# A change to a kernel

A Trainium2 kernel in Tile. Each change is traced through the code before it is run; then its result is given, and at the end why.

## The reference

~~~python
import numpy as np
import jax
import jax.numpy as jnp
from jax import lax
D_MODEL = 1024
BATCH = 1
SEQ = 1024
DEPTH = 2
HEAD_DIM = 64
N_MIXERS = 2
A_Q_HEADS = 16
A_KV_HEADS = 4
A_HALF_WINDOW = 128
B_GROUPS = ((128, 1), (512, 4), (2048, 16))
B_Q_HEADS = 8
B_KV_HEADS = 2
D_FF = -(-8 * D_MODEL // (3 * 256)) * 256
A_QKV = (A_Q_HEADS + 2 * A_KV_HEADS) * HEAD_DIM
B_QKV = len(B_GROUPS) * (B_Q_HEADS + 2 * B_KV_HEADS) * HEAD_DIM
A_OUT = A_Q_HEADS * HEAD_DIM
B_OUT = B_Q_HEADS * HEAD_DIM
N_A_LAYERS = (DEPTH + 1) // 2
N_B_LAYERS = DEPTH // 2
RMS_EPS = 1e-6
NEG = -1e30
kernel_name = "hybrid_window_dilated_alibi_encoder"
def rmsnorm(x, g):
    xf = x.astype(jnp.float32)
    y = xf * lax.rsqrt(jnp.mean(xf * xf, axis=-1, keepdims=True) + RMS_EPS)
    return (y * g.astype(jnp.float32)).astype(x.dtype)
def alibi_slopes(n):
    return jnp.asarray(2.0 ** (-8.0 * np.arange(1, n + 1) / n), dtype=jnp.float32)
def banded_attention(q, k, v, half_window, slopes, dist_scale, sink=None):
    n, L, hkv, g, dh = q.shape
    blk = half_window
    nb = -(-L // blk)
    lp = nb * blk
    qb = jnp.pad(q, ((0, 0), (0, lp - L), (0, 0), (0, 0), (0, 0))).reshape(n, nb, blk, hkv, g, dh)
    pad_kv = ((0, 0), (blk, lp - L + blk), (0, 0), (0, 0))
    kb = jnp.pad(k, pad_kv).reshape(n, nb + 2, blk, hkv, dh)
    vb = jnp.pad(v, pad_kv).reshape(n, nb + 2, blk, hkv, dh)
    kw = jnp.concatenate([kb[:, :-2], kb[:, 1:-1], kb[:, 2:]], axis=2)
    vw = jnp.concatenate([vb[:, :-2], vb[:, 1:-1], vb[:, 2:]], axis=2)
    rel = jnp.arange(3 * blk)[None, :] - blk - jnp.arange(blk)[:, None]
    kpos = jnp.arange(nb)[:, None] * blk - blk + jnp.arange(3 * blk)[None, :]
    mask = (jnp.abs(rel) <= half_window)[None] & ((kpos >= 0) & (kpos < L))[:, None, :]
    dist = (dist_scale * jnp.abs(rel)).astype(jnp.float32)
    bias = -slopes.astype(jnp.float32)[:, :, None, None] * dist
    s = jnp.einsum('nbqhgd,nbkhd->nbhgqk', qb, kw,
                   preferred_element_type=jnp.float32) * (dh ** -0.5) + bias
    s = jnp.where(mask[None, :, None, None], s, NEG)
    m = s.max(axis=-1)
    if sink is not None:
        sk = sink.astype(jnp.float32)[:, :, None]
        m = jnp.maximum(m, sk)
    p = jnp.exp(s - m[..., None])
    l = p.sum(axis=-1)
    if sink is not None:
        l = l + jnp.exp(sk - m)
    o = jnp.einsum('nbhgqk,nbkhd->nbqhgd', p, vw.astype(jnp.float32))
    o = o / jnp.moveaxis(l, -1, 2)[..., None]
    lse = jnp.moveaxis(m + jnp.log(l), -1, 2)
    o = o.reshape(n, lp, hkv, g, dh)[:, :L].astype(q.dtype)
    lse = lse.reshape(n, lp, hkv, g)[:, :L]
    return o, lse
def to_strided(t, dil):
    b, s = t.shape[:2]
    rest = t.shape[2:]
    t = t.reshape(b, s // dil, dil, *rest)
    return jnp.moveaxis(t, 2, 1).reshape(b * dil, s // dil, *rest)
def from_strided(t, b, dil):
    l = t.shape[1]
    rest = t.shape[2:]
    t = t.reshape(b, dil, l, *rest)
    return jnp.moveaxis(t, 1, 2).reshape(b, l * dil, *rest)
def windowed_gqa(h, w_in, w_out, sink):
    b, s, _ = h.shape
    gq = A_Q_HEADS // A_KV_HEADS
    dq, dk = A_Q_HEADS * HEAD_DIM, A_KV_HEADS * HEAD_DIM
    qkv = h @ w_in
    q = qkv[..., :dq].reshape(b, s, A_KV_HEADS, gq, HEAD_DIM)
    k = qkv[..., dq:dq + dk].reshape(b, s, A_KV_HEADS, HEAD_DIM)
    v = qkv[..., dq + dk:].reshape(b, s, A_KV_HEADS, HEAD_DIM)
    slopes = alibi_slopes(A_Q_HEADS).reshape(A_KV_HEADS, gq)
    o, _ = banded_attention(q, k, v, A_HALF_WINDOW, slopes, 1, sink.reshape(A_KV_HEADS, gq))
    return o.reshape(b, s, A_OUT) @ w_out
def dilated_attention(h, w_in, w_out):
    b, s, _ = h.shape
    ng = len(B_GROUPS)
    gq = B_Q_HEADS // B_KV_HEADS
    dq, dk = ng * B_Q_HEADS * HEAD_DIM, ng * B_KV_HEADS * HEAD_DIM
    qkv = h @ w_in
    q = qkv[..., :dq].reshape(b, s, ng, B_KV_HEADS, gq, HEAD_DIM)
    k = qkv[..., dq:dq + dk].reshape(b, s, ng, B_KV_HEADS, HEAD_DIM)
    v = qkv[..., dq + dk:].reshape(b, s, ng, B_KV_HEADS, HEAD_DIM)
    slopes = alibi_slopes(ng * B_Q_HEADS).reshape(ng, B_KV_HEADS, gq)
    outs, lses = [], []
    for gi, (window, dil) in enumerate(B_GROUPS):
        half = window // (2 * dil)
        o, lse = banded_attention(to_strided(q[:, :, gi], dil), to_strided(k[:, :, gi], dil),
                                  to_strided(v[:, :, gi], dil), half, slopes[gi], dil)
        outs.append(from_strided(o, b, dil))
        lses.append(from_strided(lse, b, dil))
    alpha = jax.nn.softmax(jnp.stack(lses), axis=0)
    o = jnp.einsum('nbshg,nbshgd->bshgd', alpha,
                   jnp.stack(outs).astype(jnp.float32)).astype(h.dtype)
    return o.reshape(b, s, B_OUT) @ w_out
def swiglu(h, w_in, w_out):
    gu = h @ w_in
    gate, up = jnp.split(gu, 2, axis=-1)
    return (jax.nn.silu(gate) * up) @ w_out
def setup_inputs(seed: int = 0) -> dict:
    key = jax.random.key(seed)
    ks = jax.random.split(key, 16)
    D = D_MODEL
    nrm = lambda k, shape, scale: jax.random.normal(k, shape, jnp.float32) * scale
    return {
        "x": nrm(ks[0], (BATCH, SEQ, D), 1.0),
        "c": nrm(ks[1], (BATCH, D), 1.0),
        "ada_w": nrm(ks[2], (DEPTH, D, 6 * D), 0.5 * D ** -0.5),
        "ada_b": nrm(ks[3], (DEPTH, 6 * D), 0.1),
        "norm_mix": 1.0 + nrm(ks[4], (DEPTH, D), 0.05),
        "norm_ffn": 1.0 + nrm(ks[5], (DEPTH, D), 0.05),
        "ffn_w_in": nrm(ks[6], (DEPTH, D, 2 * D_FF), D ** -0.5),
        "ffn_w_out": nrm(ks[7], (DEPTH, D_FF, D), D_FF ** -0.5),
        "a_w_in": nrm(ks[8], (N_A_LAYERS, D, A_QKV), D ** -0.5),
        "a_w_out": nrm(ks[9], (N_A_LAYERS, A_OUT, D), A_OUT ** -0.5),
        "a_sink": nrm(ks[10], (N_A_LAYERS, A_Q_HEADS), 0.5),
        "b_w_in": nrm(ks[11], (N_B_LAYERS, D, B_QKV), D ** -0.5),
        "b_w_out": nrm(ks[12], (N_B_LAYERS, B_OUT, D), B_OUT ** -0.5),
        "final_norm": 1.0 + nrm(ks[13], (D,), 0.05),
    }
def reference(x, c, ada_w, ada_b, norm_mix, norm_ffn, ffn_w_in, ffn_w_out,
              a_w_in, a_w_out, a_sink, b_w_in, b_w_out, final_norm):
    cond = jax.nn.silu(c)
    for i in range(DEPTH):
        mod = (cond @ ada_w[i] + ada_b[i])[:, None, :]
        sh1, sc1, g1, sh2, sc2, g2 = jnp.split(mod, 6, axis=-1)
        h = rmsnorm(x, norm_mix[i]) * (1 + sc1) + sh1
        j = i // N_MIXERS
        if i % N_MIXERS == 0:
            y = windowed_gqa(h, a_w_in[j], a_w_out[j], a_sink[j])
        else:
            y = dilated_attention(h, b_w_in[j], b_w_out[j])
        x = x + g1 * y
        h = rmsnorm(x, norm_ffn[i]) * (1 + sc2) + sh2
        x = x + g2 * swiglu(h, ffn_w_in[i], ffn_w_out[i])
    return rmsnorm(x, final_norm)
_drawn_inputs = setup_inputs
def setup_inputs(seed=0):
    import zlib
    import numpy as np
    out = dict(_drawn_inputs(seed))
    spreads = {}
    factors = {'norm_mix': 5.23, 'a_sink': 64.0}
    for name, (base, spread) in spreads.items():
        noise = np.random.default_rng([zlib.crc32(name.encode()), seed]).standard_normal(out[name].shape)
        drawn = base * np.exp(spread * noise) if base else spread * noise
        out[name] = jnp.asarray(drawn.astype(out[name].dtype))
    for name, factor in factors.items():
        out[name] = (out[name] * factor).astype(out[name].dtype)
    return out
~~~

## The kernel

This version passes the check below. Parts that the changes do not touch are left out, as marked.

~~~python
from collections import deque
from contextlib import ExitStack
import concourse.bass as bass
import concourse.tile as tile
from concourse import mybir
F = mybir.dt.float32
R = mybir.dt.float32r
I32 = mybir.dt.int32
AF = mybir.ActivationFunctionType
ALU = mybir.AluOpType
AX = mybir.AxisListType
P = 128
D = 1024
KT = D // P
T = 1024
HT = 512
# ... lines 17 to 23 left out
DIST = {"a": (0, 384), 0: (384, 256), 1: (640, 384), 2: (1024, 128)}
DIST_W = 1152
V_NM, V_NF, V_FN, V_C, V_AB = 0, 16, 32, 40, 48
# ... lines 27 to 38 stand in the diff
FFN_T2, FFN_SQ = 3, 2
LATER = (0, 0, 200, 0)
WAITS = (0, 2, 2, 1)
FIRST_D = tuple((d, 1) for d in range(8))
N_MAX = max(n for _, n in FIRST_D)
def f32(ap):
    return ap.bitcast(F)
def halves(t):
    return slice(t * HT, (t + 1) * HT)
def head_rows(par):
    return slice(64 * par, 64 * par + 64), slice(64 - 64 * par, 128 - 64 * par)
def run(steps):
    for _ in steps:
        pass
class Trunk:
# ... lines 54 to 62 stand in the diff
        return self.tc.tile_pool(name=name, bufs=1, space=bass.MemoryType.PSUM, reuse_waits="tile")
    def setup(self):
        nc, ctx, a = self.nc, self.ctx, self.a
# ... lines 66 to 72 stand in the diff
        c = self.const
        self.cst = c.tile([P, C_W], F, name="cst")
        self.vec = c.tile([P, V_W], F, name="vec")
        self.ones = c.tile([P, P], F, name="ones")
        self.cond = c.tile([P, KT], F, name="cond")
        self.mod = c.tile([P, 2, 48], F, name="mod")
# ... lines 79 to 81 left out
        nc.sync.dma_start(self.vec, a["vec"])
        nc.vector.memset(self.ones, 1.0)
        nc.scalar.activation(self.cond, self.vec[:, V_C:V_C + KT], AF.Silu)
# ... lines 85 to 89 left out
    def ada_columns(self, layer, acc, tr, pool, cols):
        nc = self.nc
        n = acc.shape[1] // P
        nc.vector.transpose(tr, acc)
        red = pool.tile([P, 4 * n], F, name="ada_r", tag="ada_r", bufs=2)
        nc.vector.tensor_reduce(red, tr.rearrange("p (b j) -> p b j", j=32), axis=AX.X, op=ALU.add)
        yield
        ps = self.norm_bank()
# ... lines 98 to 100 left out
        bias = self.vec[:, V_AB + 48 * layer:V_AB + 48 * layer + 48]
        nc.vector.tensor_tensor(self.mod[:, layer, cols], ps[:, 0:n], bias[:, cols], op=ALU.add)
    def ada_gain(self, layer, j, k0, k1):
# ... lines 104 to 114 stand in the diff
                s = self.cond[:, k:k + 1]
                if k == 0:
                    nc.vector.tensor_scalar(acc, w, s, None, op0=ALU.mult)
                else:
                    nc.vector.scalar_tensor_tensor(acc, w, s, acc, op0=ALU.mult, op1=ALU.add)
                if k == ADA_LATE:
                    run(rest)
                yield
            rest = self.ada_end(layer, c, acc, pool, bufs)
            next(rest)
# ... lines 125 to 137 stand in the diff
        raw = pool.tile([P, D], F, name="raw", tag="raw", bufs=n)
        self.nc.sync.dma_start(raw, src)
        self.split_w(w, raw)
        return w
    def fetch(self):
        key = self.plan.popleft()
# ... lines 144 to 146 left out
        self.ready.append((key, self.load_w(src, pool.tile([P, 2, D], R, name="w", tag="w", bufs=n))))
    def weight(self, *key):
        while len(self.ready) < len(self.wslots) and self.plan:
            self.fetch()
        got, w = self.ready.popleft()
        assert got == key, (got, key)
        return w
    def new_ssq(self, pool):
        return pool.tile([P, HT], F, name="ssq", tag="ssq", bufs=1)
# ... lines 156 to 164 left out
    def rms(self, ssq, pool, last=False, eng=None):
        nc = self.nc
        ps = self.norm_bank()
        for j in range(4):
            nc.tensor.matmul(ps[:, j:j + 1], lhsT=ssq[:, j * P:(j + 1) * P], rhs=self.ones[:, 0:1], start=True, stop=True)
        st = self.main.tile([P, 3, 4], F, name="st", tag="nst", bufs=2)
        v, y, t = st[:, 0], st[:, 1], st[:, 2]
        nc.scalar.activation(v, ps[:, 0:4], AF.Copy, bias=EPS, scale=1.0 / D)
        e = eng or nc.gpsimd
        e.tensor_scalar(y.bitcast(I32), v.bitcast(I32), -0.5, float(0x5F3759DF), op0=ALU.mult, op1=ALU.add)
        for _ in range(3):
            e.tensor_tensor(t, y, y, op=ALU.mult)
            if eng is nc.vector:
                e.scalar_tensor_tensor(t, t, -0.5, v, op0=ALU.mult, op1=ALU.mult)
                e.scalar_tensor_tensor(y, t, 1.5, y, op0=ALU.add, op1=ALU.mult)
            else:
                e.tensor_tensor(t, t, v, op=ALU.mult)
                e.tensor_scalar(t, t, -0.5, 1.5, op0=ALU.mult, op1=ALU.add)
                e.tensor_tensor(y, y, t, op=ALU.mult)
        dg = pool.tile([P, HT], F, name="dg", tag="t2", bufs=self.t2)
        for j in range(4):
            dj = dg[:, j * P:(j + 1) * P]
            if last:
                nc.scalar.activation(dj, self.ident, AF.Copy, scale=y[:, j:j + 1])
            else:
                nc.vector.tensor_scalar(dj, self.ident, y[:, j:j + 1], None, op0=ALU.mult)
        rb = self.norm_bank()
        nc.tensor.matmul(rb, lhsT=self.ones, rhs=dg, start=True, stop=True)
        return rb
    def htile(self, shape, dtype=R):
        return self.main.tile([P] + shape, dtype, name="h", tag="h", bufs=8)
    def modulate(self, x, k, rb, layer, j, pool, h):
        nc = self.nc
        sh = self.mod[:, layer, 24 * j + k:24 * j + k + 1]
        t = pool.tile([P, HT], F, name="ht", tag="t2", bufs=self.t2)
        nc.vector.scalar_tensor_tensor(t, x, self.gain[:, layer, j, k:k + 1], rb, op0=ALU.mult, op1=ALU.mult)
        nc.scalar.activation(h[0], t, AF.Identity, bias=sh)
        nc.vector.scalar_tensor_tensor(h[1], t, sh, f32(h[0]), op0=ALU.add, op1=ALU.subtract)
    def new_h(self):
        out = []
        for _ in range(KT // 2):
            h = self.htile([2, 2, HT])
            out += [(h[:, 0, 0], h[:, 0, 1]), (h[:, 1, 0], h[:, 1, 1])]
        return out
    def norm_half(self, xs, ssq, layer, j, pool, later=0):
        rb = self.rms(ssq, pool)
        h = self.new_h()
        with self.tc.high_priority(offset=-later):
            for k in range(KT):
                self.modulate(xs[k], k, rb, layer, j, pool, h[k])
        return h
    def acc3(self, ps, w, x, first, last):
        mm = self.nc.tensor.matmul
        mm(ps, lhsT=w[0], rhs=x[0], start=first, stop=False)
        mm(ps, lhsT=w[0], rhs=x[1], start=False, stop=False)
        mm(ps, lhsT=w[1], rhs=x[0], start=False, stop=last)
    def project_steps(self, ps, w, h, n=KT):
        wv = w.rearrange("p s (k f) -> p s k f", f=P)
        for k in range(n):
            if k:
                yield
# ... lines 226 to 233 stand in the diff
        got = None
        gens = deque(g for g in (second, first) if g is not None)
        n = 0
        while gens:
            g = gens.popleft()
            try:
                next(g)
                gens.append(g)
            except StopIteration as e:
                if g is first:
                    got = e.value
# ... lines 245 to 247 left out
        return got
    def tick(self, at):
        u0, n0 = self.due[0]
        for u, n in self.due[1:]:
# ... lines 252 to 254 left out
            u0, n0 = u, n
        while self.fill and self.made < n0 - 1e-6:
            self.fill_step()
# ... lines 258 to 265 stand in the diff
                self.fill.popleft()
    def project_rows(self, ps, w, h, c):
        ws = [(v[:, 0, k], v[:, 1, k]) for v in w for k in range(v.shape[2])]
        for k in range(KT):
            self.acc3(ps, (h[k][0][:, c], h[k][1][:, c]), ws[k], k == 0, k == KT - 1)
    def residual(self, x, ps, layer, c, d):
        self.nc.vector.scalar_tensor_tensor(x, ps, self.mod[:, layer, c * 8 + d:c * 8 + d + 1], x, op0=ALU.mult, op1=ALU.add)
    def ffn_begin(self, layer, name, n_act, order):
        self.layer, self.n_act = layer, n_act
        self.fes = ExitStack()
        pools = {n: self.fes.enter_context(self.sb(n + "_" + name)) for n in order.split()}
        self.pool, praw, self.pact, self.pact2, self.paux, px0, self.pwo, px1 = (pools[n] for n in ("t2", "raw", "act", "act2", "aux", "x0", "wo", "x1"))
        self.psf = self.fes.enter_context(self.psum("psf_" + name))
# ... lines 279 to 285 stand in the diff
        self.acts, self.wos = {}, {}
        self.bg = None
# ... lines 288 to 296 stand in the diff
    def act_tile(self, f):
        if f not in self.acts:
            pool, n = (self.pact2, 1) if f % self.n_act == 3 else (self.pact, 3)
            self.acts[f] = pool.tile([P, 2, T], R, name="act", tag="act", bufs=n)
        return self.acts[f]
    def swiglu(self, f, t, gate, up):
        nc = self.nc
        act = self.act_tile(f)
        s = self.pool.tile([P, HT], F, name="silu", tag="t2", bufs=self.t2)
        nc.scalar.activation(s, gate, AF.Silu)
        u = self.pool.tile([P, HT], F, name="u", tag="t2", bufs=self.t2)
        nc.vector.tensor_tensor(u, s, up, op=ALU.mult)
        nc.scalar.activation(act[:, 0, halves(t)], u, AF.Copy)
        nc.vector.tensor_tensor(act[:, 1, halves(t)], u, f32(act[:, 0, halves(t)]), op=ALU.subtract)
# ... lines 311 to 315 left out
        for _ in range(KT):
# ... lines 317 to 319 left out
    def up_early(self, layer, spill):
        spill["up"] = {}
        yield from self.up_steps(layer, 0, spill["h"], spill["up"], 0)
# ... lines 323 to 338 left out
    def down(self, fs, finish=None):
        for t in range(2):
            ssq = self.new_ssq(self.pool) if finish else None
# ... lines 342 to 356 left out
    def ffn(self, early, finish):
        todo = []
# ... lines 359 to 367 left out
    def probs(self, psp, att, qs, kh, kl, rows, lo, hi, bias, sink, n, l, width, bufs):
# ... lines 369 to 380 left out
        if sink is not None:
            st = att.tile([P, 2, 4], F, name="st", tag="st", bufs=6)
# ... lines 383 to 397 left out
    def weigh(self, psp, att, pt, chunks, out, low, par):
        nc = self.nc
        own, other = head_rows(par)
        po = psp.tile([P, HT], F, name="ps_o", tag="o", bufs=2)
        todo = []
# ... lines 403 to 406 left out
        for i, (col, v, keys) in enumerate(chunks):
# ... lines 408 to 415 left out
            yield
            if i > 1:
                weigh_chunk()
        for _ in range(WAITS[len(chunks)]):
            yield
        while todo:
            weigh_chunk()
            if todo and len(chunks) < 3:
                yield
        pv = po.rearrange("p (g q) -> p g q", q=P)
        nc.scalar.activation(low, pv[own], AF.Copy)
        nc.vector.tensor_tensor(out, pv[other], low, op=ALU.add)
    def stack_q(self, ps, par, out, view=lambda ap: ap):
# ... lines 429 to 435 stand in the diff
            b = pool.tile([P, 384], F, name="bias", tag="bias", bufs=bufs)
            self.nc.gpsimd.tensor_scalar(b[:, 0:dist.shape[1]], dist, -s, None, op0=ALU.mult)
            bs.append(b)
        return bs
    def out_spill(self, t, d, ps, layer, x_src, x_dst, ssq, pool):
        nc = self.nc
        x = pool.tile([P, HT], F, name="xst", tag="t2", bufs=self.t2)
        nc.sync.dma_start(x, x_src[d, :, halves(t)])
# ... lines 444 to 457 stand in the diff
        att = self.att = self.kqv.enter_context(self.sb("att_a"))
        self.kh = [att.tile([P, T], R, name=f"kh{i}") for i in range(4)]
        self.kl = [att.tile([P, T], R, name=f"kl{i}") for i in range(2)]
        self.vt = att.tile([P, 8, 4, P], R, name="vt")
        self.q = {}
        self.plan.extend(("a_w_q", 1, g) for g in range(4) if 6 + g >= N_FIRST)
# ... lines 464 to 469 left out
        self.plan_up(0, *range(NF))
        if 1 in self.layers:
# ... lines 472 to 479 stand in the diff
                    nc.sync.dma_start(xs[t][i][:, k:k + 2], a["x"][4 * i + k:4 * i + k + 2, :, halves(t)].rearrange("k p q -> p k q"))
            def tiles(t):
                return [xs[t][k // 4][:, k % 4] for k in range(KT)]
            self.norm_bank = lambda: psp.tile([P, HT], F, name="ps_n", tag="n")
# ... lines 484 to 496 stand in the diff
                for i in range(n):
                    w = self.htile([2 * D], F)
                    nc.sync.dma_start(w, a[f"ada_w0_{d0}"][:, 2 * i * D:2 * (i + 1) * D])
# ... lines 500 to 506 stand in the diff
                load_ada(*c)
            for ci, (d0, n) in enumerate(FIRST_D):
                ws = wss[ci]
                if ci + 2 < len(FIRST_D):
# ... lines 511 to 517 stand in the diff
                        nc.vector.tensor_scalar(acc, w, s, None, op0=ALU.mult)
                    elif k < N_DVE:
                        nc.vector.scalar_tensor_tensor(acc, w, s, acc, op0=ALU.mult, op1=ALU.add)
                    else:
                        nc.scalar.activation(acc2 if k == N_DVE else pr, w, AF.Copy, scale=s)
                        if k > N_DVE:
                            nc.gpsimd.tensor_tensor(acc2, acc2, pr, op=ALU.add)
                accs = [acc, acc2] if N_DVE < KT else [acc]
                pa = psp.tile([P, HT], F, name="ps_ada", tag="ada")
                for j in range(2 * n):
                    for ac in accs:
                        nc.tensor.matmul(pa[:, j:j + 1], lhsT=ac[:, j * P:(j + 1) * P], rhs=self.ones[:, 0:1], start=ac is acc, stop=ac is accs[-1])
# ... lines 530 to 543 left out
            with self.tc.issue_after(self.loaded):
                for _ in range(2):
                    self.fetch()
                load_x(1, 1)
            for k in range(KT):
                self.square(tiles(1)[k], k, ssq1, st)
            h.append(self.norm_half(tiles(1), ssq1, 0, 0, st))
            for i in range(2, N_FIRST):
                self.q_out_a((i - 2) // 4, (i - 2) % 4, 0, pss[i])
        return h
    def k_out_a(self, j, t, ps):
        nc = self.nc
        for par in range(2):
            own, other = head_rows(par)
# ... lines 558 to 564 stand in the diff
            self.stack_q(ps, par, o)
            self.q[(p, g, par, t)] = o
    def layer_a(self, h, x_src):
        nc, a, sb = self.nc, self.a, self.sb
        self.t2, self.sq = 4, ("t2", 4)
# ... lines 570 to 576 stand in the diff
        x_mid = self.dram.tile([KT, P, HT], F, name="x_mid_a")
        def k_tile(j, t):
            ps = self.bank()
            self.project(ps, self.weight("a_w_k", j), h[t])
            self.k_out_a(j, t, ps)
        def v_tile(w, tb):
            ps = self.bank()[:, 0:256]
# ... lines 584 to 617 stand in the diff
        dist = wk.tile([P, 384], F, name="dist")
        nc.sync.dma_start(dist, a["dist"][:, 0:384])
        def first(hd, b, bias):
            p, par, t = hd // 2, hd % 2, b // 4
            lo, hi = (0 if b > 0 else P), (384 if b < 7 else 256)
            k0 = (b - 1) * P
            own, _ = head_rows(par)
            c = slice((b % 4) * P, (b % 4) * P + P)
            ml = wk.tile([P, 2, 4], F, name="ml", tag="ml", bufs=6)
            return self.probs(psp, wk, [q[(p, g, par, t)][:, c] for g in range(4)], kh[hd][:, k0 + lo:k0 + hi], kl[p][own, k0 + lo:k0 + hi],
                              own, lo, hi, bias, [self.sink[:, s, 4 * hd:4 * hd + 4] for s in range(2)], ml[:, 0], ml[:, 1], 384, (1, 11))
        def second(hd, b, pt, oT):
            p, par = hd // 2, hd % 2
            own, other = head_rows(par)
            cs = [c for c in range(3) if 0 <= b - 1 + c <= 7]
            os = wk.tile([P, HT], F, name="os", tag="t2", bufs=self.t2)
            osv = os.rearrange("p (g q) -> p g q", q=P)
            yield from self.weigh(psp, wk, pt, [(c * P, vt[:, b - 1 + c, hd], P) for c in cs], osv[own], osv[other], par)
            osv = osv[own]
            c = slice((b % 4) * P, (b % 4) * P + P)
            nc.scalar.activation(oT[p][0][own, :, c], osv, AF.Copy)
            nc.gpsimd.tensor_tensor(oT[p][1][own, :, c], osv, f32(oT[p][0][own, :, c]), op=ALU.subtract)
        def out_proj(ps, d, oT):
            return self.project_steps(ps, self.weight("a_w_out", d), [(oT[k // 4][0][:, k % 4], oT[k // 4][1][:, k % 4]) for k in range(KT)])
        spill = {}
        def out_0(d):
            ps = self.bank()
# ... lines 645 to 655 stand in the diff
            if i % 16 == 0:
                oTs.append([[self.htile([4, HT]) for _ in range(2)] for _ in range(2)])
            if b % 4 == 0:
                bias = self.bias_tiles(wk, dist, SLOPE_A[4 * hd:4 * hd + 4], 6)
            pt = self.weave(i, first(hd, b, bias), second(*pend.popleft()) if len(pend) > 1 else None)
            pend.append((hd, b, pt, oTs[t]))
        while self.fill:
            self.fill_step()
        while pend:
            run(second(*pend.popleft()))
        es.close()
        self.kqv.close()
        self.ffn_begin(layer, "a", 3, ORDER_A)
        self.hf[0] = spill["h"]
        self.swiglu(0, 0, *(spill["up"][gu, 0] for gu in range(2)))
        for k in range(KT):
            nc.sync.dma_start(self.xs[0][k], x_mid[k])
        self.ffn_more()
        ssq = self.new_ssq(self.pool)
# ... lines 675 to 697 left out
    def layer_b(self, h, x_src):
        nc, a, sb = self.nc, self.a, self.sb
        layer = 1
        dram = self.dram
        vd = dram.tile([T, 3, 2, P], F, name="vd")
        qd = dram.tile([3, 4, 2, P, T], F, name="qd")
        od = [None, dram.tile([P, 4, T], F, name="od1"), dram.tile([P, 4, 2, HT], F, name="od2")]
        sd = [[dram.tile([2, 64, 64], F, name=f"sd{t}_{i}") for i in range(3)] for t in range(2)]
# ... lines 706 to 712 stand in the diff
        self.raw = deque([(self.main, 1), (kp, 1)])
        stats = [kp.tile([P, 2, 8, 2, 4], F, name=f"stat{i}") for i in range(3)]
        dist = {}
# ... lines 716 to 720 left out
        def view(gi):
            if gi == 0:
                return lambda ap: ap
            return lambda ap: ap.rearrange("p (i r) -> p r i", r=(0, 4, 16)[gi])
# ... lines 725 to 730 left out
        def k_tile(gi, t):
            if gi not in ks:
                ks[gi] = ([kp.tile([P, T], R, name="kh", tag="kh", bufs=4) for _ in range(2)], kp.tile([P, T], R, name="kl", tag="kl", bufs=2))
            kh, kl = ks[gi]
            ps = self.bank()
            yield from self.project_steps(ps, self.weight("b_w_k", gi), h[t])
            for par in range(2):
                own, other = head_rows(par)
# ... lines 739 to 742 left out
        def v_tile(w, tb, pool):
            ps = self.bank()[:, 0:384]
            self.project_rows(ps, w, h[tb // 4], slice((tb % 4) * P, (tb % 4) * P + P))
            pv = ps.rearrange("p (h d) -> p h d", d=64)
            vs = pool.tile([P, 6, P], R, name="vs", tag="vs", bufs=2)
            nc.scalar.activation(vs[:, :, 0:64], pv, AF.Copy)
            nc.vector.tensor_tensor(vs[:, :, 64:128], pv, f32(vs[:, :, 0:64]), op=ALU.subtract)
            nc.sync.dma_start(vd[tb * P:(tb + 1) * P].rearrange("p g h d -> p (g h) d"), f32(vs))
        def q_tile(gi, g, t):
            ps = self.bank()
            yield from self.project_steps(ps, self.weight("b_w_q", gi, g), h[t])
            for par in range(2):
                o = kp.tile([P, HT], R, name="qo", tag="qo", bufs=3)
# ... lines 756 to 778 stand in the diff
            v = wk.tile([P, 8, P], R, name="v", tag="v", bufs=2)
            src = vd[:, gi, kv]
            if gi == 0:
# ... lines 782 to 791 left out
        def first(gi, kv, u, q2, bias, v):
            own, _ = head_rows(kv)
            kh, kl = ks[gi]
            lo, hi, k0, bo = 0, 256, 0, 0
            if gi == 0:
                lo, hi = (64 if u == 0 else 0), (192 if u == 7 else 256)
                k0 = u * P - 64
                chunks = [(lo, v[:, u], P - lo), (P, v[:, (u + 1) % 8], hi - P)]
            elif gi == 1:
# ... lines 801 to 803 left out
                chunks = [(lo, v[:, u // 2 * 2], P), (lo + P, v[:, u // 2 * 2 + 1], 64)]
            else:
                hi, k0 = P, u * P
                chunks = [(0, v[:, u], P)]
# ... lines 808 to 814 left out
        def second(gi, kv, u, pt, chunks):
            own, other = head_rows(kv)
# ... lines 817 to 873 left out
        def out_load(t, i):
            if t == 0:
                x = self.htile([2, 2, HT], F)
                got = [x[:, 0], x[:, 1]]
            else:
                got = [tile2(wk, *c) for c in (("q2", 2), ("pp", 3))[i:i + 1] * 2]
# ... lines 880 to 886 left out
        def combine_load(t, i):
            got = out_load(t, i)
# ... lines 889 to 901 left out
                s, w2, w3 = (wk.tile([P, HT], F, name=n, tag="t2", bufs=self.t2) for n in ("s", "w2", "w3"))
# ... lines 903 to 916 left out
        spill = {}
        def out_0(d):
            ps = self.bank()
            yield from out_proj(ps, d, oTs[0])
            if d == 0:
                spill["ssq"] = self.new_ssq(wk)
                spill["x"] = []
                for i in range(2):
                    x = self.htile([4, HT], F)
                    nc.sync.dma_start(x, x_src[4 * i:4 * i + 4, :, halves(0)].rearrange("k p q -> p k q"))
                    spill["x"] += [x[:, k] for k in range(4)]
            self.residual(spill["x"][d], ps, layer, 2, d)
            self.square(spill["x"][d], d, spill["ssq"], wk)
            if d == KT - 1:
                spill["h"] = self.norm_half(spill["x"], spill["ssq"], layer, 1, wk)
        o1 = [wk.tile([P, 4, HT], F, name=f"o1_{t}") for t in range(2)]
# ... lines 933 to 939 stand in the diff
            units += [(0, kv, u) for kv in range(2) for u in range(4 * t, 4 * t + 4)]
        pend = deque()
        got = {}
        for i, (gi, kv, u) in enumerate(units):
            if i % 2 == 0:
                q2 = wk.tile([P, 4, 256], R, name="q2", tag="q2", bufs=2)
                src = qd[gi, :, kv].rearrange("g p c -> p g c")
                if gi == 2:
                    for j in range(2):
                        for t in range(2):
# ... lines 950 to 954 left out
            if i in (0, 8) or i >= 16 and i % 4 == 0:
                bias = self.bias_tiles(wk, dist[gi], SLOPE_B[8 * gi + 4 * kv:8 * gi + 4 * kv + 4], 5)
                v = v_load(gi, kv, i // 32)
            pend.append((gi, kv, u) + self.weave(i, first(gi, kv, u, q2, bias, v), second(*pend.popleft()) if len(pend) > 1 else None))
# ... lines 959 to 975 left out
        got = [combine_load(1, 0)]
# ... lines 977 to 990 left out
        ssq = self.new_ssq(self.pool)
        for d in range(KT):
# ... lines 993 to 995 left out
            nc.sync.dma_start(x, x_src[d, :, halves(1)])
            self.residual(x, ps, layer, 2, d)
            self.square(x, d, ssq, self.pool)
        self.hf[1] = self.norm_half(self.xs[1], ssq, layer, 1, self.pool)
        self.up(3, (0,))
        return 4
    def run(self):
        nc, a = self.nc, self.a
        self.setup()
        if self.layers[0] == 0:
            h = self.start()
        else:
# ... lines 1008 to 1016 stand in the diff
            def finish(t, ssq):
                if last:
                    rbs.append(self.rms(ssq, self.pool, True))
                    if t == 0:
                        return
                    for t, rb in enumerate(rbs):
                        with self.tc.issue_after(self.summed):
                            for k in range(KT):
                                x = self.xs[t][k]
                                nc.vector.scalar_tensor_tensor(x, x, self.vec[:, V_FN + k:V_FN + k + 1], rb, op0=ALU.mult, op1=ALU.mult)
                                nc.sync.dma_start(self.out[k, :, halves(t)], x)
                else:
                    h.append(self.norm_half(self.xs[t], ssq, self.layers[n + 1], 0, self.pool, LATER[t]))
                    for k in range(KT):
                        nc.sync.dma_start(x_src[k, :, halves(t)], self.xs[t][k])
            self.bg = None if last else self.ada_steps(self.layers[n + 1], (1, 0, 2, 3, 4, 5), self.paux)
            self.ffn(early, finish)
            self.fes.close()
    def start_plain(self):
# ... lines 1036 to 1039 left out
        with self.sb("startp") as st:
            run(self.ada_steps(1, range(6), st))
            for t in range(2):
                ssq = self.new_ssq(st)
# ... lines 1044 to 1062 left out
def _arrays(np, i):
    c = np.ascontiguousarray
    def cols(w, idx):
# ... lines 1066 to 1113 left out
~~~

## The check

Each version is built for the chip and then run in the instruction-level simulator with its race detector on. The run must end, and the outputs must be finite and agree with the reference within bounds. A version can fail by a data race, a semaphore race, a deadlock, NaN or inf, wrong values, a read of memory that it has not written, or a refusal by the build. The simulator fills memory that was never written with NaN and refuses most reads of bytes that still belong to an earlier tile. Tile gives a tile its slot at its first write; tiles of one tag take their slots in the order in which the code first writes them, while other ready work may be reordered; a deadlock over slots is found when the kernel is built.

## Change 1, to the kernel above

~~~diff
--- before.py
+++ after.py
@@ -27,12 +27,17 @@
 V_W = 144
 N_FIRST = 6
 ADA_LATE = 1
+PRE_PE = True
+PRE_BUFS = 4, 1
+PRE = (2,) * 14
+PRE_LAG = 9
 N_DVE = 5
 A_BUFS = 2
 RAW1 = 3
-FILL_A = ((0, 0), (3, 0), (18, 64), (29, 128), (32, 136))
-FILL_B = ((0, 32), (16, 64), (24, 96), (32, 136), (39, 160), (43, 192), (47, 200))
-LOOK = 2
+FILL_A = ((0, 4), (0.5, 4), (1, 5), (3, 6), (18, 64), (31, 122), (32, 136))
+FILL_B = ((0, 30), (18, 76), (22, 96), (33, 136), (43, 160), (43.5, 202))
+BANKS_B = "to"
+LOOK_A, LOOK_B = 1, 6
 EARLY_A = 3
 ORDER_A = "x0 raw act act2 wo aux t2 x1"
 ORDER_B = "t2 raw act act2 aux x0 wo x1"
@@ -54,9 +59,9 @@
     def __init__(self, ctx, tc, a, out, layers=(0, 1)):
         self.tc, self.nc, self.a, self.out, self.layers = tc, tc.nc, a, out, layers
         self.ctx = ctx
-        self.w_low = self.nc.gpsimd
         self.t2, self.sq = 3, ("t2", 3)
         self.plan, self.ready = deque(), deque()
+        self.ada_pe = False
     def sb(self, name):
         return self.tc.tile_pool(name=name, bufs=1, reuse_waits="tile")
     def psum(self, name):
@@ -66,7 +71,7 @@
         self.const = ctx.enter_context(self.sb("const"))
         self.main = ctx.enter_context(self.sb("main"))
         self.psn = ctx.enter_context(self.psum("psn"))
-        self.banks = deque([(self.psn, 2)])
+        self.banks = deque([(self.psn, "d", 2)])
         self.wslots = deque([(self.main, 2)])
         self.norm_bank = self.bank
         self.dram = ctx.enter_context(self.tc.tile_pool(name="dram", bufs=1, space=bass.MemoryType.DRAM))
@@ -104,11 +109,11 @@
         off = (V_NF if j else V_NM) + 8 * layer
         self.nc.vector.scalar_tensor_tensor(self.gain[:, layer, j, k0:k1], self.mod[:, layer, 24 * j + 8 + k0:24 * j + 8 + k1], 1.0,
                                             self.vec[:, off + k0:off + k1], op0=ALU.add, op1=ALU.mult)
-    def ada_steps(self, layer, chunks, pool, bufs=2):
+    def ada_steps(self, layer, chunks, pool, bufs=2, abufs=1):
         nc = self.nc
         rest = iter(())
         for c in chunks:
-            acc = pool.tile([P, D], F, name="ada_acc", tag="ada_acc", bufs=1)
+            acc = pool.tile([P, D], F, name="ada_acc", tag="ada_acc", bufs=abufs)
             for k in range(KT):
                 w = pool.tile([P, D], F, name="ada_w", tag="ada_w", bufs=bufs)
                 nc.sync.dma_start(w, self.a["ada_w"][layer, k * P:(k + 1) * P, c * D:(c + 1) * D])
@@ -125,13 +130,23 @@
             yield
         run(rest)
     def ada_end(self, layer, c, acc, pool, bufs):
+        if self.ada_pe:
+            yield
+            ps = self.norm_bank()
+            for j in range(KT):
+                self.nc.tensor.matmul(ps[:, j:j + 1], lhsT=acc[:, j * P:(j + 1) * P], rhs=self.ones[:, 0:1], start=True, stop=True)
+            cols = slice(8 * c, 8 * c + 8)
+            self.nc.vector.tensor_tensor(self.mod[:, layer, cols], ps[:, 0:KT], self.vec[:, V_AB + 48 * layer:V_AB + 48 * layer + 48][:, cols], op=ALU.add)
+            if c in (1, 4):
+                self.ada_gain(layer, c // 3, 0, KT)
+            return
         tr = pool.tile([P, D], F, name="ada_t", tag="ada_w", bufs=bufs)
         yield from self.ada_columns(layer, acc, tr, pool, slice(8 * c, 8 * c + 8))
         if c in (1, 4):
             self.ada_gain(layer, c // 3, 0, KT)
     def split_w(self, w, raw):
         self.nc.scalar.activation(w[:, 0], raw, AF.Copy)
-        self.w_low.tensor_tensor(w[:, 1], raw, f32(w[:, 0]), op=ALU.subtract)
+        self.nc.gpsimd.tensor_tensor(w[:, 1], raw, f32(w[:, 0]), op=ALU.subtract)
     def load_w(self, src, w):
         pool, n = self.raw[0]
         self.raw.rotate(1)
@@ -226,8 +241,8 @@
             self.acc3(ps, (wv[:, 0, k], wv[:, 1, k]), h[k], k == 0, k == n - 1)
     def project(self, ps, w, h):
         run(self.project_steps(ps, w, h))
-    def fill_start(self, steps, due):
-        self.fill, self.due, self.made, self.marks = deque(steps), due, 0, []
+    def fill_start(self, steps, due, look):
+        self.fill, self.due, self.look, self.made, self.marks = deque(steps), due, look, 0, []
         while self.made < due[0][1]:
             self.fill_step()
     def weave(self, unit, first, second):
@@ -258,8 +273,8 @@
     def fill_step(self):
         self.made += 1
         with ExitStack() as es:
-            if len(self.marks) > LOOK:
-                es.enter_context(self.tc.issue_after(self.marks[-1 - LOOK]))
+            if len(self.marks) > self.look:
+                es.enter_context(self.tc.issue_after(self.marks[-1 - self.look]))
             try:
                 next(self.fill[0])
             except StopIteration:
@@ -279,7 +294,7 @@
         self.t2, self.sq = FFN_T2, ("sq", FFN_SQ)
         self.raw = deque([(self.main, 1), (praw, 1)])
         self.wslots = deque([(self.main, 2)])
-        self.banks = deque([(self.psf, 6)])
+        self.banks = deque([(self.psf, "d", 6)])
         self.norm_bank = lambda: self.psn.tile([P, HT], F, name="ps_d", tag="d", bufs=2)
         self.xs = [[pool.tile([P, HT], F, name=f"x{t}_{k}") for k in range(KT)] for t, pool in enumerate((px0, px1))]
         self.hf = [None, None]
@@ -288,9 +303,9 @@
     def ffn_more(self):
         self.wslots = deque([(self.main, 2)] * 2 + [(self.paux, 1)])
     def bank(self):
-        pool, n = self.banks[0]
+        pool, tag, n = self.banks[0]
         self.banks.rotate(-1)
-        return pool.tile([P, HT], F, name="ps_d", tag="d", bufs=n)
+        return pool.tile([P, HT], F, name="ps_d", tag=tag, bufs=n)
     def step(self):
         if self.bg is not None:
             next(self.bg, None)
@@ -429,7 +444,7 @@
         nc = self.nc
         own, other = head_rows(par)
         nc.scalar.activation(out[own], view(ps[own]), AF.Copy, scale=0.125)
-        nc.vector.scalar_tensor_tensor(out[other], view(ps[own]), 0.125, f32(out[own]), op0=ALU.mult, op1=ALU.subtract)
+        self.evac = nc.vector.scalar_tensor_tensor(out[other], view(ps[own]), 0.125, f32(out[own]), op0=ALU.mult, op1=ALU.subtract).ins
     def bias_tiles(self, pool, dist, slopes, bufs):
         bs = []
         for s in slopes:
@@ -444,14 +459,9 @@
         self.residual(x, ps, layer, 2, d)
         nc.sync.dma_start(x_dst[d], x)
         self.square(x, d, ssq, pool)
-    def spilled_h(self, x_src, ssq, layer, pool):
-        rb = self.rms(ssq, pool)
-        h = self.new_h()
-        for k in range(KT):
-            x = pool.tile([P, HT], F, name="xst", tag="t2", bufs=self.t2)
-            self.nc.sync.dma_start(x, x_src[k])
-            self.modulate(x, k, rb, layer, 1, pool, h[k])
-        return h
+        got = self.att.tile([P, HT], F, name="xm", tag="q", bufs=16)
+        nc.sync.dma_start(got, x_dst[d])
+        return got
     def start(self):
         nc, a = self.nc, self.a
         self.kqv = ExitStack()
@@ -472,8 +482,9 @@
             self.plan_b()
         self.raw2_es = ExitStack()
         self.raw2 = self.raw2_es.enter_context(self.sb("raw2"))
-        with self.sb("start") as st, self.psum("ps_start") as psp:
+        with self.sb("start") as st, self.sb("first") as sf, self.psum("ps_start") as psp:
             xs = [[], []]
+            ssq1 = st.tile([P, HT], F, name="ssq1")
             def load_x(t, i):
                 xs[t].append(self.htile([4, HT], F) if (t, i) == (1, 0) else st.tile([P, 4, HT], F, name="xs", tag="xs", bufs=2))
                 for k in range(0, 4, 2):
@@ -484,13 +495,12 @@
             for i in range(2):
                 load_x(0, i)
             self.setup_late()
-            ssq = self.new_ssq(st)
+            ssq = self.new_ssq(sf)
             for k in range(KT):
                 self.square(tiles(0)[k], k, ssq, st)
             rb = self.rms(ssq, st, eng=nc.vector)
             pss = [self.bank() for _ in range(2)] + [psp.tile([P, HT], F, name=f"ps{i}") for i in range(N_FIRST - 2)]
             h = [self.new_h()]
-            ssq1 = st.tile([P, HT], F, name="ssq1")
             wss, raws = [], []
             def load_ada(d0, n):
                 ws = []
@@ -500,7 +510,7 @@
                     ws += [w[:, c:c + 2 * P * n] for c in range(0, 2 * D, 2 * P * n)]
                 wss.append(ws)
                 for d in range(d0, d0 + n):
-                    raw = st.tile([P, N_FIRST * P], F, name="raw1", tag="raw1", bufs=RAW1)
+                    raw = sf.tile([P, N_FIRST * P], F, name="raw1", tag="raw1", bufs=RAW1)
                     raws.append(raw)
                     self.loaded = nc.sync.dma_start(raw, a["a_w_first"][d]).ins
             for c in FIRST_D[:2]:
@@ -511,7 +521,7 @@
                     load_ada(*FIRST_D[ci + 2])
                 if ci + 3 == len(FIRST_D):
                     load_x(1, 0)
-                acc, acc2, pr = (st.tile([P, 2 * P * N_MAX], F, name="acc0", tag=tag, bufs=A_BUFS)[:, 0:2 * P * n] for tag in ("acc0", "acc1", "acc2"))
+                acc, acc2, pr = (sf.tile([P, 2 * P * N_MAX], F, name="acc0", tag=tag, bufs=A_BUFS)[:, 0:2 * P * n] for tag in ("acc0", "acc1", "acc2"))
                 for k in range(KT):
                     w, s = ws[k], self.cond[:, k:k + 1]
                     if k == 0:
@@ -558,7 +568,7 @@
             hd = self.kh[2 * j + par]
             nc.scalar.activation(hd[own, halves(t)], ps[own], AF.Copy)
             nc.scalar.activation(hd[other, halves(t)], ps[own], AF.Copy)
-            nc.vector.tensor_tensor(self.kl[j][own, halves(t)], ps[own], f32(hd[own, halves(t)]), op=ALU.subtract)
+            self.evac = nc.vector.tensor_tensor(self.kl[j][own, halves(t)], ps[own], f32(hd[own, halves(t)]), op=ALU.subtract).ins
     def q_out_a(self, p, g, t, ps):
         for par in range(2):
             o = self.att.tile([P, HT], R, name="q", tag="q", bufs=16)
@@ -570,7 +580,7 @@
         layer = 0
         es = ExitStack()
         psp = es.enter_context(self.psum("psa"))
-        self.banks = deque([(self.psn, 2)])
+        self.banks = deque([(self.psn, "d", 2)])
         self.wslots = deque([(self.main, 2)])
         self.norm_bank = self.bank
         kh, kl, vt, q = self.kh, self.kl, self.vt, self.q
@@ -584,34 +594,42 @@
             self.project_rows(ps, w, h[tb // 4], slice((tb % 4) * P, (tb % 4) * P + P))
             pv = ps.rearrange("p (h d) -> p h d", d=64)
             nc.scalar.activation(vt[:, tb, :, 0:64], pv, AF.Copy)
-            nc.vector.tensor_tensor(vt[:, tb, :, 64:128], pv, f32(vt[:, tb, :, 0:64]), op=ALU.subtract)
+            self.evac = nc.vector.tensor_tensor(vt[:, tb, :, 64:128], pv, f32(vt[:, tb, :, 0:64]), op=ALU.subtract).ins
         def q_tile(p, g, t):
             ps = self.bank()
             yield from self.project_steps(ps, self.weight("a_w_q", p, g), h[t])
             self.q_out_a(p, g, t, ps)
-        with self.raw2_es, sb("pre") as pre:
+        with self.raw2_es, sb("pre_w") as prew, sb("pre") as pre:
             self.norm_bank = lambda: psp.tile([P, HT], F, name="ps_n", tag="o", bufs=2)
-            bg = self.ada_steps(0, (2, 3, 4), pre, 4)
-            def step(n):
-                for _ in range(n):
-                    next(bg, None)
+            bg = self.ada_steps(0, (2, 3, 4), pre, *PRE_BUFS)
+            self.ada_pe = PRE_PE
+            w = prew.tile([P, 3, KT, 256], R, name="wv")[:, 0:2]
+            todo = deque(PRE)
+            done = []
+            def step():
+                done.append(self.evac)
+                with ExitStack() as s:
+                    if len(done) > PRE_LAG:
+                        s.enter_context(self.tc.issue_after(done[-1 - PRE_LAG]))
+                    for _ in range(todo.popleft()):
+                        next(bg, None)
             for g in range(4):
                 if 2 + 4 + g >= N_FIRST:
                     run(q_tile(1, g, 0))
-                    step(2)
-            w = pre.tile([P, 2, KT, 256], R, name="wv")
+                    step()
             for i in range(2):
                 self.load_w(a["a_w_v"][i], w[:, :, 4 * i:4 * i + 4].rearrange("p s k f -> p s (k f)"))
             for tb in range(4):
                 v_tile([w], tb)
-                step(2)
+                step()
             for j in range(2):
                 k_tile(j, 1)
-                step(2)
+                step()
             for tb in range(4, 8):
                 v_tile([w], tb)
-                step(2)
-            step(99)
+                step()
+            run(bg)
+        self.ada_pe = False
         self.norm_bank = self.bank
         wk = es.enter_context(sb("work_a"))
         self.raw = deque([(self.main, 1)])
@@ -645,11 +663,12 @@
             yield from out_proj(ps, d, oTs[0])
             if d == 0:
                 spill["ssq"] = self.new_ssq(wk)
-            self.out_spill(0, d, ps, layer, x_src, x_mid, spill["ssq"], wk)
+                spill["x"] = []
+            spill["x"].append(self.out_spill(0, d, ps, layer, x_src, x_mid, spill["ssq"], wk))
             if d == KT - 1:
-                spill["h"] = self.spilled_h(x_mid, spill["ssq"], layer, wk)
+                spill["h"] = self.norm_half(spill["x"], spill["ssq"], layer, 1, wk)
         oTs = []
-        self.fill_start([q_tile(p, g, 1) for p in range(2) for g in range(4)] + [out_0(d) for d in range(KT)] + [self.up_early(layer, spill)], FILL_A)
+        self.fill_start([q_tile(p, g, 1) for p in range(2) for g in range(4)] + [out_0(d) for d in range(KT)] + [self.up_early(layer, spill)], FILL_A, LOOK_A)
         units = [(t, hd, b) for t in range(2) for hd in range(4) for b in range(4 * t, 4 * t + 4)]
         pend = deque()
         for i, (t, hd, b) in enumerate(units):
@@ -706,7 +725,7 @@
         ad = [[dram.tile([8, HT], F, name=f"ad{t}_{i}") for i in range(3)] for t in range(2)]
         es = ExitStack()
         psp = es.enter_context(self.psum("psb"))
-        self.banks = deque([(self.psn, 2)])
+        self.banks = deque([(self.psn, "d", 2)])
         self.wslots = deque([(self.main, 2)])
         self.norm_bank = self.bank
         kp = es.enter_context(sb("att_b"))
@@ -756,23 +775,25 @@
                 n = (1, 4, 16)[gi]
                 self.stack_q(ps, par, o if gi == 0 else o.rearrange("p (r i) -> p r i", r=n), view(gi))
                 nc.sync.dma_start(qd[gi, g, par, :, halves(t)], f32(o))
-        self.w_low = nc.vector
+        self.banks += [(psp, tag, 2) for tag in BANKS_B]
         with sb("pre_b") as pre:
-            raws = [pre.tile([P, 768], F, name="rawv", tag="rawv", bufs=2) for _ in range(4)]
+            raws = [pre.tile([P, 768], F, name="rawv", tag="rawv", bufs=4) for _ in range(4)]
             w = []
             for t in range(2):
                 run(k_tile(2, t))
+                if t == 0:
+                    for g in range(4):
+                        nc.sync.dma_start(raws[g], a["b_w_v"][g])
                 for g in range(4):
                     run(q_tile(2, g, t))
                     if t == 0:
                         w.append(pre.tile([P, 2, 768], R, name=f"wv{g}"))
-                        nc.sync.dma_start(raws[g], a["b_w_v"][g])
                         self.split_w(w[g], raws[g])
                 if t == 0:
                     w = [x.rearrange("p s (k f) -> p s k f", f=384) for x in w]
                 for tb in range(4 * t, 4 * t + 4):
                     v_tile(w, tb, pre)
-        self.w_low = nc.gpsimd
+        self.banks = deque([(self.psn, "d", 2)])
         self.t2, self.sq = 3, ("t2", 3)
         wk = es.enter_context(sb("work_b"))
         def v_load(gi, kv, t):
@@ -933,7 +954,7 @@
         oTs = [None, None]
         steps = [k_tile(1, t) for t in range(2)] + [q_tile(gi, g, 0) for gi in (1, 0) for g in range(4)]
         steps += [k_tile(0, t) for t in range(2)] + [q_tile(gi, g, 1) for gi in (1, 0) for g in range(4)]
-        self.fill_start(steps + [out_0(d) for d in range(KT)] + [self.up_early(layer, spill)], FILL_B)
+        self.fill_start(steps + [out_0(d) for d in range(KT)] + [self.up_early(layer, spill)], FILL_B, LOOK_B)
         units = [(2, kv, u) for kv in range(2) for u in range(8)]
         for t in range(2):
             units += [(1, kv, 2 * r + t) for kv in range(2) for r in range(4)]
@@ -1008,9 +1029,7 @@
             h = self.start_plain()
         x_src = a["x"]
         for n, layer in enumerate(self.layers):
-            self.w_low = nc.gpsimd
             early = (self.layer_a if layer == 0 else self.layer_b)(h, x_src)
-            self.w_low = nc.vector
             last = n == len(self.layers) - 1
             h, rbs = [], []
             x_src = None if last else self.dram.tile([KT, P, T], F, name="xd")
~~~

### Trace

1. Hunks in order.
- Constants: new `PRE_*`; `FILL_A`, `FILL_B` and the look distances change; `BANKS_B = "to"`.
- `w_low` removed; `ada_pe` added; bank entries become (pool, tag, n).
- `ada_steps`/`ada_end`: `abufs`, and a PE column sum into `norm_bank()`.
- `split_w`: low half always on gpsimd.
- `fill_start`/`fill_step`: per-call `look`.
- `stack_q`, `k_out_a`, `v_tile`: record `self.evac`.
- `out_spill` reloads `x_dst[d]` into an `att` tile of tag "q"; `spilled_h` removed.
- `start`: new pool `first` for ssq, raw1 and the accumulators.
- `layer_a`: pool `pre_w`, 14 background steps with `issue_after`, `norm_half` on the reloaded tiles.
- `layer_b`: six PSUM slots while projecting; four `rawv` slots with early DMAs.

2. `ada_end` on PE. The matmul takes `acc[:, j*P:(j+1)*P]` (K=128, M=128) with one ones column, so `ps[m, j]` is the sum over partitions for column 128j+m. That is the layout of `mod[:, layer, 8c+j]`. Every column is a complete start/stop group, so bits cleared by a later `start` lose no partial sum. DVE reads one PSUM and one SBUF input, which is legal.

3. With `abufs=1`, do the late matmuls clash with the next accumulator? `next(rest)` stops at the first `yield`, and `run(rest)` comes at k=1 of the next chunk, after the code has written the new acc at k=0. That write needs the old slot, whose release depends on all accessors, the matmuls included. The matmuls need only the old acc, ones and a slot of "o", never the new acc. `issue_after` ties DVE instructions to older evacuations and leaves PE free. No cycle.

4. The step count: 4 q tiles, 4 v, 2 k and 4 v give 14 calls, and `PRE` has 14 entries. `self.evac` is set by a q tile before the first `step()`. `done[-10]` is always an older instruction.

5. Space. `att` is kh 16384 + kl 8192 + vt 16384 + q 32768 = 73728 bytes. `main` has h 65536, w 16384 and raw 4096. `pre_w` is 24576; `pre` is 16384 + 4096 = 20480. Together these make 204800, or 208896 with one 4096-byte slot in `raw2`. About 208 KiB is 212992, leaving 4096 for constants; vec, ones, cond and mod take 576 + 512 + 32 + 384 = 1504. `C_W` and the `raw2` count are left out, so the exact total cannot be formed, and no overflow is shown.

6. `xm` in tag "q". The order is 16 tiles for t=0, 16 for t=1, then 8 `xm`. Each `xm` needs a t=1 q slot: head 0 frees four after unit 19 and head 1 four after unit 23. `out_0(0)` ends at fill step 72, near unit 20; `out_0(4)` ends at step 104, near unit 27. Those releases depend on no `xm`, so the loads can wait without a cycle. The reload follows `nc.sync.dma_start(x_dst[d], x)`, a dependence that Tile tracks through the DRAM tile. `att` stays open until `kqv.close()`, after the fill is exhausted.

7. `FILL_A`: are q tiles ready? A project of n=8 yields seven times and ends on the eighth call, so each q tile costs 8 steps. Unit 16 needs the four p=0 tiles, 32 steps; the line from (3, 6) to (18, 64) gives 56. Unit 24 needs 64, reached at 18. `out_0` starts after 64, at unit 18, and `second` of unit 15 runs at i=17. All are in time.

8. `layer_b` projections. `banks` becomes d, t, o, two slots each. Each bank tile is 2048 bytes, one bank. After the reset the attention takes "t" and "o" in code order; the `weigh` line that takes "t" is left out, and nothing printed conflicts. Four raws in four slots: all DMAs are written before the splits. The gpsimd subtract touches only SBUF.

9. `FILL_B`: does each q projection precede its read? The steps are k(1) 2x8=16, q(1,·,0) to 48, q(0,·,0) to 80, k(0) to 96, q(1,·,1) to 128, q(0,·,1) to 160. Units are gi=2 at 0..15, gi=1 t=0 at 16..23, gi=0 t=0 at 24..31, gi=1 t=1 at 32..39, gi=0 t=1 at 40..47.
- Unit 16 needs 48: 30 + 46·16/18 = 70.9. Met.
- Unit 24 needs 96: reached at 22. Met.
- Unit 32 needs 128: 96 + 40·10/11 = 132.4. Met.
- Unit 40 needs 160: between (33, 136) and (43, 160), 136 + 24·7/10 = 152.8, so 153 steps. Not met. The former table had (39, 160).

10. What is missing at unit 40? `q_tile(0,3,1)` covers steps 153..160, and its `nc.sync.dma_start(qd[gi, g, par, :, halves(t)], f32(o))` comes in the last one. At i=40, `if i % 2 == 0:` loads `q2` with `src = qd[gi, :, kv].rearrange("g p c -> p g c")`, all four g, for u=4,5, columns 512..767. Those belong to `halves(1)`. For g=3 the code has not written them yet.

11. Could something save it? Tile derives dependences from traced order, so the load gets no wait on a later write; the later write instead waits for the load. The interpolation lines inside `tick` are left out, but `made < n0 - 1e-6` and flat segments such as (0, 4),(0.5, 4) point to a linear schedule. Running one unit ahead would still give 155.2. The final `while` over the fill runs after the units. `qd` has its own DRAM storage and this part has no earlier writer, so the load brings NaN for g=3.

12. After that the NaN q enters the score matmul of unit 40 and spreads through exp and the sums. In the simulator, the never-written region of the partly written DRAM tile `qd` shows as NaN rather than as another tile's bytes. `FILL_B`'s end count 202 exceeds the number of steps, but `while self.fill` makes that harmless.

13. Weighing: the certain fault, if the schedule is linear, is the g=3 read at unit 40 ahead of its write, on every hardware schedule. Space in step 5 is a lesser doubt. The forecast is NaN on the way, with the unwritten read as its cause; the reservation is the unseen lines of `tick`.

Verdict before the run: it produces NaN or inf (chance of passing: 27 in 100).

### Result

The version produced NaN or inf.

~~~text
NonfiniteError: qd_9260 has 32768 nan elements, 25%
~~~

## Trying a fix

Steps 9 and 10 found this. The `q2` load at unit 40 reads 4 × 128 × 256 = 131072 elements of `qd`; the 32768 NaN elements are one g, 25%. `FILL_B` must supply 160 steps before unit 40, while its hold until 43 can stay.

~~~diff
--- before.py
+++ after.py
@@ -36,5 +36,5 @@
 RAW1 = 3
 FILL_A = ((0, 4), (0.5, 4), (1, 5), (3, 6), (18, 64), (31, 122), (32, 136))
-FILL_B = ((0, 30), (18, 76), (22, 96), (33, 136), (43, 160), (43.5, 202))
+FILL_B = ((0, 30), (18, 76), (22, 96), (33, 136), (39, 160), (43, 160), (43.5, 202))
 BANKS_B = "to"
 LOOK_A, LOOK_B = 1, 6
~~~

All 160 projection steps are written by position 39, so the last `qo` store precedes the load at unit 40, and Tile orders the pair. Units 16, 24 and 32 keep their margins. The output projection still starts after 43, so it meets its inputs no earlier than before. The earlier q tiles only bring the last reads of `h[1]` forward, which frees slots sooner. What remains is a fault in the parts that the simulator had not reached. Chance of passing: 85 in 100.

The patched version passed the check.

The run bears out that 160 steps before unit 40 remove the NaN and bring up no second fault; the patched version was not run on a chip. The patch cures the order. That "All 160 projection steps are written by position 39" rests on left-out lines of `tick`. Given up is the slower pace: four steps a unit from 33 to 39 in place of 2.4, then the hold until 43.

## Why change 1 failed

Deciding rule: Tile's dependences follow the traced access history, so a store that the code writes after a load gives that load no wait. Nothing but the pace in `FILL_B` places the group 0 stores of `halves(1)` ahead of their loads. Before the change the entry `(39, 160)` protected them.

A chip would be harmed as well (not run): by the code, the load is issued with nothing ordering it after the store, and would bring in old DRAM contents.

The trace in hindsight. Steps 9 to 11 decided it, and they hold. The spread that step 12 describes was not seen: the message names `qd`, the source of the load, and not a later tile. The linear form of `tick`, left out, was a guess in steps 6, 7, 9 and 11; the 25% supports it, since it fits 152 steps or more but fewer than 160. Step 5's space total could not be formed; the failing version got through the build, so space is settled. Step 6's "q" slots gave no build deadlock either, and step 8's left-out `weigh` line did no harm: the patched version keeps the same PSUM tags and passes.

To carry over. When a fill table that paces producers is retuned, compute the count reached at each consumer's first load and compare it with the step that ends its last producer. A read traced before the write that should feed it gets no wait on that write.
